# Two-layer hybrid mixer backbone with dense FFN and routed mixture-of-experts layer

A Trainium2 kernel in Tile, and a series of changes to it. Each change is traced through the code, then its result is given.

The kernel runs two mixer layers, a dense FFN and an eight-expert layer, then a final norm. Matmuls go through TensorE into PSUM pools, ScalarE and VectorE evacuate them, and many operands are split into high and low F32R parts that `mm3` multiplies. In the expert layer, `NBIG` = 4 experts run with 128 token slots through `load_e`, and four run with 64 through `load_raw`. There, each weight load that `prefetch` has not already made takes a staging tile from `slot32`, which first walks `first`, then rotates `ring` and drops names that `until` has expired; an overflow block under `tc.If` reruns `expert` for tokens beyond capacity. Semaphores come from the framework's tracking of tile accesses, and a tile waits for a slot of its tag until every access of the earlier holder is done.

## The inputs

The reference program's inputs, by name, type and shape:

~~~text
x: float32 [1, 256, 1024]
c: float32 [1, 1024]
ctx: float32 [1, 256, 1024]
c_ctx: float32 [1024]
w_mod: float32 [2, 1024, 6144]
b_mod: float32 [2, 6144]
g_norm1: float32 [2, 1024]
g_norm2: float32 [2, 1024]
w_in: float32 [2, 1024, 3104]
gla_w_dec_up: float32 [2, 2, 16, 128]
gla_b_dec: float32 [2, 2, 128]
gla_g_norm: float32 [2, 64]
diff_lambda: float32 [2, 4, 64]
diff_g_norm: float32 [2, 128]
na_rpb: float32 [2, 4, 15, 31]
w_out: float32 [2, 1024, 1024]
w_ffn_gate: float32 [1, 1024, 2816]
w_ffn_up: float32 [1, 1024, 2816]
w_ffn_down: float32 [1, 2816, 1024]
w_router: float32 [1, 1024, 8]
w_moe_gate: float32 [1, 8, 1024, 3584]
w_moe_up: float32 [1, 8, 1024, 3584]
w_moe_down: float32 [1, 8, 3584, 1024]
g_final: float32 [1024]
~~~

## The kernel

This version passes the check below. Parts that the changes do not touch are left out, as marked.

~~~python
import math
from contextlib import ExitStack
import numpy as np
import concourse.bass as bass
import concourse.tile as tile
from concourse import mybir
from concourse.bass import ds, ts
from concourse.masks import make_identity
from concourse._compat import with_exitstack
F32 = mybir.dt.float32
F32R = mybir.dt.float32r
U32 = mybir.dt.uint32
I32 = mybir.dt.int32
AF = mybir.ActivationFunctionType
ALU = mybir.AluOpType
AX = mybir.AxisListType
PSUM = bass.MemoryType.PSUM
P = 128
D = 1024
KD = 8
NL = 256
NT = 512
FD = 2816
FE = 3584
NE = 8
EPS = 1e-6
PRI = 1
FILLS = "21011010111002110010110011100|11|11100021101|00|2101101110212121110|2".split("|")
PF = (1, 3)
NBIG = 4
FB = 896
FK = FB // 128
CAPS = [P] * NBIG + [P // 2] * (NE - NBIG)
LN_EXP = "natural_log_exp_and_others"
C_GQ, C_GV, C_GD, C_DQ, C_DK, C_DV, C_NQ, C_NK, C_NV = 0, 256, 768, 800, 1312, 1824, 2336, 2592, 2848
TAB = {}
TAB_N = 0
# ... lines 38 to 41 left out
TAB_C = TAB["triu"][0]
TAB_D = TAB["scF"][0] - TAB_C
def host_consts():
    t = np.zeros((P, TAB_N), np.float32)
    def put(name, v):
        o, n = TAB[name]
        t[:, o:o + n] = np.asarray(v, np.float32).reshape(-1, n)
# ... lines 49 to 84 left out
):
# ... lines 86 to 91 left out
    def f32(ap):
        return ap.bitcast(F32)
    const = ctx.enter_context(tc.tile_pool(name="const", bufs=1))
    ident = const.tile([P, P], F32, name="ident")
    make_identity(nc, ident)
    ones = const.tile([P, P], F32, name="ones")
    nc.vector.memset(ones, 1.0)
    eps_t = const.tile([P, 1], F32, name="eps_t")
    nc.vector.memset(eps_t, EPS)
    res = ctx.enter_context(tc.tile_pool(name="res", bufs=1))
    xT = res.tile([P, KD, NT], F32, name="xT")
    vT = const.tile([P, 2, P], F32, name="vT")
    modT = [const.tile([P, 48, 2], F32, name=f"modT{l}") for l in range(2)]
    Sz = const.tile([P, KD, 32], F32, name="Sz")
    nc.gpsimd.memset(Sz, 0.0)
    big = ExitStack()
    wk = big.enter_context(tc.tile_pool(name="wk", bufs=2))
    hp = big.enter_context(tc.tile_pool(name="hp", bufs=1))
    wp = big.enter_context(tc.tile_pool(name="wp", bufs=2))
    pmm = big.enter_context(tc.tile_pool(name="pmm", bufs=2, space=PSUM))
    ptp = big.enter_context(tc.tile_pool(name="ptp", bufs=2, space=PSUM))
    psc = big.enter_context(tc.tile_pool(name="psc", bufs=4, space=PSUM))
    def tmp(name):
        return wk.tile([P, 512], F32, tag="t", name=name, bufs=8)
    def bank(pool, name):
        return pool.tile([P, 512], F32, tag="b", name=name)
    def load_w(dram, kk, n):
        w32 = wp.tile([P, 2048], F32, tag="w32", name="w32", bufs=3)
        wh = wp.tile([P, 2048], F32R, tag="wh", name="wh", bufs=2)
        wl = wp.tile([P, 2048], F32R, tag="wl", name="wl", bufs=2)
# ... lines 122 to 128 left out
    def mm3(ps, stat, mov, first, last):
        (sh, sl), (mh, ml) = stat, mov
        mm(ps, lhsT=sh, rhs=mh, start=first, stop=False)
        mm(ps, lhsT=sh, rhs=ml, start=False, stop=False)
        mm(ps, lhsT=sl, rhs=mh, start=False, stop=last)
# ... lines 134 to 149 left out
    sp = sps.enter_context(tc.tile_pool(name="sp", bufs=14))
    xld = []
    for t in range(4):
        xld.append(sp.tile([P, D], F32, tag="ld", name="xld"))
        nc.sync.dma_start(xld[t], (x if t < 2 else ctxt)[0, (t % 2) * P:(t % 2) * P + P, :])
    ssq0 = const.tile([P, 4], F32, name="ssq0")
    for t in range(4):
        jk = wp.tile([P, 1024], F32, tag="wmod", name="sqj", bufs=3)
# ... lines 158 to 176 left out
    sc_e = const.tile([P, 16], F32, name="sc_e")
# ... lines 178 to 182 left out
    def mod_finish(l, c0, ps, n):
        row = tmp("mrow")
        act(row[:, :n], ps[:, :n], AF.Copy)
        pt = bank(ptp, "ptmod")
        nq = n // P
        for q in range(nq):
            nc.tensor.transpose(pt[:, q * P:(q + 1) * P], row[:, q * P:(q + 1) * P], ident)
        mt = modT[l][:, c0 // P:c0 // P + nq, :]
        nc.vector.reduce_sum(mt, pt[:, :n].rearrange("p (q g s) -> p q s g", g=4, s=32)[:, :, 0:2, :], axis=AX.X)
        tt(mt, mt, bmT[l][:, c0 // P:c0 // P + nq].unsqueeze(2).to_broadcast([P, nq, 2]), ALU.add)
    def mod_cols(l, c0, n, pool=None):
        ps = bank(psc, "psmod")
        for k0 in (0, 4):
            if pool:
                w32 = pool.tile([P, D], F32, tag="ld", name="wmod0")
            else:
                w32 = wp.tile([P, 1024], F32, tag="wmod", name="wmod", bufs=3)
# ... lines 200 to 206 left out
    Amod = const.tile([P, 2, 2, KD, 2], F32, name="Amod")
    def make_A(l, n, ks=(0, 2, 4, 6)):
        g = (g1T if n == 0 else g2T)[l]
        o = 8 if n == 0 else 32
        for k in ks:
            a = Amod[:, l, n, k:k + 2]
            nc.vector.tensor_scalar_add(a, modT[l][:, o + k:o + k + 2, :], 1.0)
            tt(a, a, g[:, k:k + 2].unsqueeze(2).to_broadcast([P, 2, 2]), ALU.mult)
    def sumsq(acc, k, W):
        sq = tmp("sq")
        dst = acc[0] if k == 0 else sq
        act(dst[:, :W], xT[:, k, :W], AF.Square)
        if k == KD - 1:
            acc.append(sq)
        elif k:
            tt(acc[0][:, :W], acc[0][:, :W], sq[:, :W], ALU.add)
    def norm_rstd(acc, W):
        ps = bank(psc, "psn")
        for i in range(2):
            mm(ps[:, :W], lhsT=ones, rhs=acc[i][:, :W], start=i == 0, stop=i == 1)
        r = tmp("rstd")
        act(r[:, :W], ps[:, :W], AF.Ln, bias=eps_t, scale=1.0 / D)
        act(r[:, :W], r[:, :W], AF.Exp, scale=-0.5)
        return r
    def h_tiles():
        return (hp.tile([P, KD, NT], F32R, tag="hH", name="hH"),
                hp.tile([P, KD, NT], F32R, tag="hL", name="hL"))
# ... lines 234 to 244 left out
    def tb(name, src=None, base=0):
        o, n = TAB[name]
        return (src if src is not None else tab)[:, o - base:o - base + n]
    flip = [0]
    def copy_bal(dst, src, scale=None):
        flip[0] ^= 1
        if flip[0]:
            act(dst, src, AF.Copy, scale=1.0 if scale is None else scale)
        elif scale is None:
            nc.vector.tensor_copy(dst, src)
        else:
            nc.vector.tensor_scalar_mul(dst, src, scale)
    def win(l, c0, n):
        return w_in[l, :, c0:c0 + n].rearrange("(k p) n -> p k n", p=P)
    class FirstProj:
        def __init__(self, l, W):
            self.l, self.W = l, W
        def load(self):
            g32 = tmp("g32")[:, :256]
            g = wk.tile([P, 512], F32R, tag="t", name="gdw", bufs=8)
# ... lines 265 to 271 left out
        def load_v(self):
            self.wv = load_w(win(self.l, C_GV, 256), KD, 256)
        def run(self, h, ks):
            for k in ks:
                for j in range(2):
                    mm(self.ps[0][:64, :], lhsT=self.ws[0][:, k, :], rhs=h[j][:, k, :], start=k == 0 and j == 0, stop=k == KD - 1 and j == 1)
                for i, wc in ((1, self.W), (2, NT)):
                    m0, w = (i - 1) * P, self.ws[1]
                    mm3(self.ps[i][:, :wc], (w[0][:, k, m0:m0 + P], w[1][:, k, m0:m0 + P]),
                        (h[0][:, k, :wc], h[1][:, k, :wc]), k == 0, k == KD - 1)
        def out(self, dsts):
            for i, (d, n) in enumerate(zip(dsts, (64, P, P))):
                copy_bal(d[:n], self.ps[i][:n, :d.shape[1]])
# ... lines 285 to 303 left out
    def proj_tok(l, h, c0, ncols, tiles, dst, w0=None):
        hH, hL = h
        for b0 in range(0, ncols, 256):
            w = w0 or load_w(win(l, c0 + b0, 256), KD, 256)
            for t in tiles:
                ps = bank(pmm, "psq")
                for k in range(KD):
                    mm3(ps[:, :256], (hH[:, k, t * P:(t + 1) * P], hL[:, k, t * P:(t + 1) * P]),
                        (w[0][:, k, :], w[1][:, k, :]), k == 0, k == KD - 1)
                copy_bal(dst[:, t, b0:b0 + 256], ps[:, :256])
    def gla(l, h, fp, gqk, gv, gg, qdt, kit, stl, fill):
        full = l == 0
        QW = NT if full else NL
# ... lines 317 to 343 left out
        for d in range(2):
# ... lines 345 to 361 left out
            dec = wk.tile([P, 8], F32, tag="gdec", name="gdec")
# ... lines 363 to 384 left out
            S = None
            st = {}
            us = {}
            for tp in ((2, 0) if d == 0 else (2, 0)):
# ... lines 389 to 399 left out
                for n in order:
# ... lines 401 to 411 left out
                    S = Sn
# ... lines 413 to 416 left out
        for t in qt:
            parts = []
            for d in range(2):
# ... lines 420 to 424 left out
                am = (wk.tile([P, 512], F32, tag="att", name="gat", bufs=4) if d == 0 else tmp("gatb")).rearrange("p (h n) -> p h n", n=P)
# ... lines 426 to 432 left out
        for t in qt:
# ... lines 434 to 448 left out
            ss = wk.tile([P, 4], F32, tag="gss", name="gss")
# ... lines 450 to 458 left out
    def gla_mix(l, gg, mixH, mixL):
        for t in range(4 if l == 0 else 2):
            pt = bank(ptp, "pto")
            for j in range(2):
                nc.tensor.transpose(pt[:, j * P:(j + 1) * P], gg[:, t, j * P:(j + 1) * P], ident)
            pv = pt[:, :256].rearrange("p (j n) -> p j n", n=P)
            cs = slice(t * P, (t + 1) * P)
            act(mixH[:, 0:2, cs], pv, AF.Copy, scale=ggT[l])
            stt(mixL[:, 0:2, cs], pv, ggT[l], f32(mixH[:, 0:2, cs]), op0=ALU.mult, op1=ALU.subtract)
    def softmax_rows(ps, W, nsum, pe, col):
        mx = wk.tile([P, 1], F32, tag="mx", name="mx", bufs=6)
        nc.vector.tensor_reduce(mx, ps[:, :W], axis=AX.X, op=ALU.max, negate=True)
        act(pe[:, :W], ps[:, :W], AF.Exp, bias=mx, accum_out=nsum[:, col:col + 1])
    def transpose_keys(dst, qi, src, nk):
        pt = bank(ptp, "ptp")
        for kc in range(nk):
            nc.tensor.transpose(pt[:, kc * P:(kc + 1) * P], src[:, kc * P:(kc + 1) * P], ident)
        for j in range(0, nk, 2):
            copy_bal(dst[j // 2][:, :, qi * P:(qi + 1) * P],
                     pt[:, j * P:(j + 2) * P].rearrange("p (k n) -> p k n", n=P))
    def scores(name, q, k, W, q0, k0):
        ps = [bank(psc, name) for _ in range(2)]
        for m in range(2):
            r = slice(64 * m, 64 * m + 64)
            mm(ps[m][:, :W], lhsT=q[r, q0:q0 + P], rhs=k[r, k0:k0 + W], start=True, stop=True)
        return ps
    def rope(z, h0):
        pr = bank(psc, "psr")
        for j in range(2):
            mm(pr[:, j * NL:(j + 1) * NL], lhsT=tb("rot"), rhs=z[:, h0 + j, :NL], start=True, stop=True)
        t1 = tmp("rt1").rearrange("p (j n) -> p j n", n=NL)
        t2 = tmp("rt2").rearrange("p (j n) -> p j n", n=NL)
        tt(t1, z[:, h0:h0 + 2, :NL], tb("cos").unsqueeze(1).to_broadcast([P, 2, NL]), ALU.mult)
        tt(t2, pr.rearrange("p (j n) -> p j n", n=NL), tb("sin").unsqueeze(1).to_broadcast([P, 2, NL]), ALU.mult)
        tt(z[:, h0:h0 + 2, :NL], t1, t2, ALU.add)
    def diff(l, dq, dk, dv, heads, fill):
        for h in heads:
            for s in range(2 if l == 0 else 1):
                k0 = 0 if s == 0 else NL
                W = NT - k0
                nk = W // P
                aT = [wk.tile([P, 512], F32, tag="att", name="aT", bufs=4).rearrange("p (k n) -> p k n", n=NL)
                      for _ in range(nk // 2)]
                for qi in range(2):
                    pe = []
                    sm = wk.tile([P, 2], F32, tag="sm", name="sm", bufs=4)
# ... lines 505 to 527 left out
    def na_bias_load(l):
        nb = zp.tile([P, 2, 4, 4, 64], F32, tag="z5", name="nbias")
        base = rpb[l]
        for qi in range(2):
            for rr in range(2):
                for h in range(4):
                    src = bass.AP(base.tensor, base.offset + h * 465 + (4 + 2 * qi + rr) * 31 - 48,
                                  [[1, 64], [31, 4], [1, 64]])
                    nc.gpsimd.dma_start(nb[64 * rr:64 * rr + 64, qi, h], src)
        return nb
# ... lines 538 to 547 left out
    def na(l, nq, nk_, nv, bias, fill):
        began = False
        for s in range(2 if l == 0 else 1):
            k0 = 0 if s == 0 else NL
            W = NT - k0
            nk = W // P
            for hp_ in range(2):
                aTs = [[wk.tile([P, 512], F32, tag="att", name="nT", bufs=4).rearrange("p (k n) -> p k n", n=NL)
                        for _ in range(nk // 2)] for _ in range(2)]
                for qi in range(2):
                    ps2 = scores("psn_", nq[:, hp_], nk_[:, hp_], W, s * NL + qi * P, k0)
                    for hh in range(2):
# ... lines 560 to 562 left out
                        sm = wk.tile([P, 2], F32, tag="sm", name="smn", bufs=4)
# ... lines 564 to 579 left out
    def residual(ps, l, g0, m, W):
        for s in range(W // NL):
            cs = slice(s * NL, s * NL + NL)
            stt(xT[:, m, cs], ps[:, cs], modT[l][:, g0 + m, s:s + 1], xT[:, m, cs], op0=ALU.mult, op1=ALU.add)
    def mixer(l, h, fp, fill):
        nonlocal zp
        W = NT if l == 0 else NL
        zs = ExitStack()
        zr = ExitStack()
        zp = zs.enter_context(tc.tile_pool(name="zp", bufs=1, reuse_waits="tile"))
        zq = zr.enter_context(tc.tile_pool(name="zq", bufs=1, side="right", reuse_waits="tile"))
        gqk = zp.tile([P, W + NT], F32, tag="z0", name="gqk")
        gv = zp.tile([P, 4, 256], F32, tag="z1", name="gv")
        gg = zp.tile([P, W // P, 256], F32, tag="z2", name="gg")
        dq = zp.tile([P, 4, W], F32, tag="dq", name="dq")
        qdt = zp.tile([P, 2, W], F32, tag="z3", name="qdt")
        st0 = zp.tile([P, 7, 256], F32, tag="z5", name="st0")
        dk = zq.tile([P, 4, NT], F32, tag="dk", name="dk")
        dv = zq.tile([P, 4, NT], F32, tag="dv", name="dv")
        kit = zq.tile([P, 2, W], F32, tag="z4", name="kit")
        st1 = zq.tile([P, 7 if l == 0 else 6, 256], F32, tag="z6", name="st1")
# ... lines 601 to 617 left out
        nq = zp.tile([P, 2, W], F32, tag="z0", name="nq")
        nk_ = zp.tile([P, 2, NT], F32, tag="z3", name="nk")
        nv = zp.tile([P, 4, 256], F32, tag="z1", name="nv")
# ... lines 621 to 628 left out
        mH = hp.tile([P, KD, NT], F32R, tag="hH", name="mH")
        mL = hp.tile([P, KD, NT], F32R, tag="hL", name="mL")
        def split(ks):
            for k in ks:
                sv = dq[:, k - 2, :W] if k < 6 else nq[:, k - 6, :W]
                act(mH[:, k, :W], sv, AF.Copy)
                tt(mL[:, k, :W], sv, f32(mH[:, k, :W]), ALU.subtract)
# ... lines 636 to 656 left out
    def ffn(h, fill):
        hH, hL = h
        fs = ExitStack()
        fp = fs.enter_context(tc.tile_pool(name="fp", bufs=12))
        acc = None
        for f0, f1 in ((0, 12), (12, 22)):
            gs = []
            for fb in range(f0, f1, 2):
                wg = load_w(wf_g[0, :, fb * P:(fb + 2) * P].rearrange("(k p) n -> p k n", p=P), KD, 256)
                wu = load_w(wf_u[0, :, fb * P:(fb + 2) * P].rearrange("(k p) n -> p k n", p=P), KD, 256)
                for fi in range(2):
# ... lines 668 to 676 left out
                    gh = fp.tile([P, NT], F32R, tag="gh", name="gh")
                    gl = fp.tile([P, NT], F32R, tag="gl", name="gl")
# ... lines 679 to 696 left out
    def filler(todo, plan):
        plan = list(plan)
        def fill():
            for _ in range(int(plan.pop(0)) if plan else 0):
                if todo:
                    todo.pop(0)()
        return fill
    def pool(name, bufs=1, **kw):
        return ctx.enter_context(tc.tile_pool(name=name, bufs=bufs, reuse_waits="tile", **kw))
# ... lines 706 to 709 left out
    def open_ring():
        nonlocal mr32, wr, tab2
        mr32 = pool("mr32", 1, side="right")
        wr = mr32.tile([P, KD, 32], F32, name="wr")
        nc.gpsimd.memset(wr, 0.0)
        nc.gpsimd.dma_start(wr[:, :, 0:NE], w_router[0].rearrange("(k p) e -> p k e", p=P))
        tab2 = mr32.tile([P, TAB_D], F32, name="tab2")
        nc.gpsimd.dma_start(tab2, k_tab[:, TAB_C:TAB_C + TAB_D])
    def ring_tile(nm):
        return mr32.tile([P, 2048], F32, tag=nm, name="e32")
    def convert(i, w32, dram, kk, n, pl):
        wh = pl.tile([P, 2048], F32R, tag="wh", name="eh")
        wl = pl.tile([P, 2048], F32R, tag="wl", name="el")
# ... lines 723 to 738 left out
    def prefetch(i):
        nonlocal mpr
        if i == 0:
            mpr = pool("mpr", 2, side="right")
        ready[i] = convert(i, ring_tile(f"r{i}"), wm_g[0, 0, i * 512:(i + 1) * 512, 0:512].rearrange("(k p) n -> p k n", p=P), 4, 512, mpr)
# ... lines 744 to 751 left out
    def start_mods(k0):
        mod_cols(0, P * k0, 256, sp)
        mod_cols(0, D + P * k0, 256, sp)
# ... lines 755 to 766 left out
    lamc = const.tile([P, 2], F32, name="lamc")
# ... lines 768 to 770 left out
    lsum = const.tile([P, 4], F32, name="lsum")
# ... lines 772 to 777 left out
    gdl = const.tile([P, 2], F32, name="gdl")
# ... lines 779 to 781 left out
    tabp = big.enter_context(tc.tile_pool(name="tabp", bufs=1))
    tab = tabp.tile([P, TAB_C], F32, name="tab")
    nc.sync.dma_start(tab, k_tab[:, 0:TAB_C])
    mskF = tabp.tile([P, 2, P], U32, name="mskF")
    nc.sync.dma_start(mskF, k_mask)
    todo = [lambda j=j: mod_cols(0, 256 * j, 256) for j in range(8, 24)]
    todo += [lambda j=j: mod_cols(1, 256 * j, 256) for j in range(24)]
    acc = mixer(0, h, fp, filler(todo, FILLS[0]))
    make_A(0, 1)
# ... lines 791 to 796 left out
    acc = ffn(h, filler(todo, FILLS[2]))
    tc.keep_in_program_order(nc.scalar.preload_act_table_set(LN_EXP))
    make_A(1, 0)
    fill = filler(todo, FILLS[3])
# ... lines 801 to 820 left out
    mp = pool("mp")
    mpc = pool("mpc")
    mp2 = pool("mp2")
    mpw = pool("mpw")
    mp3 = pool("mp3")
    pgu = pool("pgu", 1, space=PSUM)
    pdn = pool("pdn", 1, space=PSUM)
    pmt = pool("pmt", 2, space=PSUM)
    slots = {"w": lambda: mpw.tile([P, 2048], F32, tag="w32", name="e32"),
             "c": lambda: mpc.tile([P, 2048], F32, tag="w32", name="e32"),
             "mh": lambda: mpr.tile([P, 2048], F32, tag="wh", name="e32"),
             "ml": lambda: mpr.tile([P, 2048], F32, tag="wl", name="e32"),
             "ch": lambda: mpc.tile([P, 2048], F32, tag="wh", name="e32"),
             "cl": lambda: mpc.tile([P, 2048], F32, tag="wl", name="e32"),
             "xm": lambda: mp.tile([P, 2048], F32, tag="xeL1", name="e32"),
             "xh": lambda: mp.tile([P, 2048], F32, tag="xeH0", name="e32"),
             "xl": lambda: mp.tile([P, 2048], F32, tag="xeL0", name="e32"),
             "xt": lambda: mp2.tile([P, 2048], F32, tag="xtk", name="e32"),
             "y": lambda: mp2.tile([P, 2048], F32, tag="y", name="e32"),
             "xc": lambda: xT[:, :, NL:NT]}
    first = ["r0", "r1", "r2", "w", "c", "r0", "r1", "xh", "xl", "xt", "y", "r2", "xc"]
    ring = ["w", "c", "r0", "r1", "xh", "xl", "xt", "y", "r2", "xc"]
    until = {"xc": 36, "xt": 42, "y": 42, "xh": 62, "xl": 62}
    htH = mp.tile([P, 2, D], F32R, name="htH")
    htL = mp.tile([P, 2, D], F32R, name="htL")
    S = mp.tile([P, 2, NE, P], F32R, name="S")
    gates = mp.tile([P, 2, NE], F32, name="gates")
    posm = mp.tile([P, 2, NE], F32, name="posm")
    lg = mp.tile([P, 2, NE], F32, name="lg")
    sel = mp.tile([P, 2, NE], F32, name="sel")
    sc1 = mp.tile([P, 4], F32, name="sc1")
    cnt = mp.tile([P, NE], F32, name="cnt")
    posp = mp.tile([P, 2, NE], F32, name="posp")
    gatp = mp.tile([P, 2, NE], F32, name="gatp")
    perm = mp.tile([P, NE, NE], F32, name="perm")
    base = mp.tile([P, NE], F32, name="base")
    ordi = mp.tile([P, NE], I32, name="ordi")
    cnti = mp.tile([P, 1], I32, name="cnti")
    ssq = mp.tile([P, 2], F32, name="ssq")
    rank = mp2.tile([P, 2, NE, 2, NE], F32, name="rank")
    lgT = mp2.tile([P, NL], F32, name="lgT")
    plg = bank(pmt, "plg")
    for k in range(KD):
        g = 32 * (k % 4)
        mm(plg[g:g + 32, :NL], lhsT=wr[:, k, :], rhs=xT[:, k, NL:NT], start=k < 4, stop=k >= 4, skip_group_check=True)
    act(lgT, plg[:, :NL], AF.Copy)
    plt = bank(pmt, "plt")
    for t in range(2):
        nc.tensor.transpose(plt[:, t * P:(t + 1) * P], lgT[:, t * P:(t + 1) * P], ident)
    hts = []
    hpt = []
    for q in range(2):
        for t in range(2):
            if q == 0:
                hpt.append(pgu.tile([P, 2, 512], F32, tag="pg" if t == 0 else "pu", name="pht"))
            pt = hpt[t][:, q]
            for k in range(4):
                nc.tensor.transpose(pt[:, k * P:(k + 1) * P], xT[:, 4 * q + k, NL + t * P:NL + (t + 1) * P], ident)
            hts.append((t, slice(q * 512, (q + 1) * 512), pt))
    nc.vector.reduce_sum(lg, plt[:, 0:2 * P].rearrange("p (t g s) -> p t s g", g=4, s=32)[:, :, 0:NE, :], axis=AX.X)
    a0 = lg.unsqueeze(2).to_broadcast([P, 2, NE, NE])
# ... lines 882 to 888 left out
    def split_h(i0, n):
        for t, cs, pt in hts[i0:i0 + n]:
            tc.keep_in_program_order(act(htH[:, t, cs], pt, AF.Copy))
            tc.keep_in_program_order(tt(htL[:, t, cs], pt, f32(htH[:, t, cs]), ALU.subtract))
    split_h(0, 1)
    ppos = bank(pmt, "ppos")
    mm(ppos[:, 0:16], lhsT=tb("triu", tab2, TAB_C), rhs=sel.rearrange("p t e -> p (t e)"), start=True, stop=False,
       skip_group_check=True)
    mm(ppos[:, 8:16], lhsT=ones, rhs=sel[:, 0, :], start=False, stop=True, skip_group_check=True)
    stt(posm, ppos[:, 0:16].rearrange("p (t e) -> p t e", e=NE), 1.0, sel, op0=ALU.add, op1=ALU.mult)
    def onehots(e0, n, pos):
        return tt(S[:, :, e0:e0 + n, :], tb("iota", tab2, TAB_C).rearrange("p (a b n) -> p a b n", a=1, b=1).to_broadcast([P, 2, n, P]),
           pos[:, :, e0:e0 + n].unsqueeze(3).to_broadcast([P, 2, n, P]), ALU.is_equal)
    def onehots_twice():
        n = NE - NBIG
        it = tb("iota", tab2, TAB_C)[:, 0:P // 2].rearrange("p (a b n) -> p a b n", a=1, b=1).to_broadcast([P, n, 2, P // 2])
        for t in range(2):
            tt(S[:, t, NBIG:NE, :].rearrange("p e (d n) -> p e d n", d=2), it,
               posp[:, t, NBIG:NE].rearrange("p (e a b) -> p e a b", a=1, b=1).to_broadcast([P, n, 2, P // 2]), ALU.is_equal)
# ... lines 908 to 916 left out
    xtk = mp2.tile([P, 2, D], F32, tag="xtk", name="xtk")
    ga2b, y32, gfb, ga2s = xT[:, 0:4, NL:NT], xT[:, 4:8, NL:NT], xT[:, 0:4, 0:NL], xT[:, 6:8, 0:NL]
    def part(ap, o):
        return ap[:, 2 * o:2 * o + 2]
    def half(ap):
        return ap.rearrange("p (a n) -> p a n", n=NL)
    def order_experts():
# ... lines 924 to 927 left out
        key = mp.tile([P, NE], F32, name="key")
        nc.vector.tensor_copy(key, cnt)
        nc.vector.memset(key[:, 0:1], 2.0 * NL)
        rk = mp.tile([P, NE, 2, NE], F32, name="rk")
# ... lines 932 to 936 left out
        rank1 = mp.tile([P, NE], F32, name="rank1")
# ... lines 938 to 941 left out
        for src, dst in ((posm, posp), (gates, gatp)):
            w = mp.tile([P, 2, NE, NE], F32, tag="pw", name="pw")
# ... lines 944 to 946 left out
    def order_index():
        i8 = tb("iota", tab2, TAB_C)[:, 0:NE]
        capr = tb("cap", tab2, TAB_C)
        w = mp.tile([P, 2, NE, NE], F32, tag="pw", name="pw")
        o = mp.tile([P, NE], F32, name="o")
# ... lines 952 to 957 left out
        over = mp.tile([P, NE], F32, name="over")
        tt(over, cnt, base, ALU.subtract)
        ov = mp.tile([P, 1], F32, name="ov")
# ... lines 961 to 964 left out
    def load_order():
        for p in range(1, NE):
            which[p] = nc.values_load(ordi[0:1, p:p + 1], engines=(mybir.EngineType.SP,), min_val=0, max_val=NE - 1)
    def add_x():
        for t in range(2):
            for q in range(2):
                pt = bank(pmt, "pxt")
                for k in range(4):
                    nc.tensor.transpose(pt[:, k * P:(k + 1) * P], xT[:, 4 * q + k, t * P:(t + 1) * P], ident)
                cs = slice(q * 512, (q + 1) * 512)
                tt(xtk[:, t, cs], xtk[:, t, cs], pt, ALU.add)
    def row_bc(dst, col):
        for q in range(2):
            pt = bank(pmt, "pbc")
            for k in range(4):
                mm(pt[:, k * P:(k + 1) * P], lhsT=col(4 * q + k).to_broadcast([P, P]), rhs=ident, start=True, stop=True)
            copy_bal(part(dst, q), half(pt))
    def slot32(i):
        if i < len(first):
            nm = first[i]
        else:
            nm = ring.pop(0)
            while i >= until.get(nm, i + 1):
                nm = ring.pop(0)
            ring.append(nm)
        return slots[nm]() if nm in slots else ring_tile(nm)
    def load_e(dram, kk, n):
        i = n_load[0]
        n_load[0] += 1
        wh, wl = ready[i] if i in ready else convert(i, slot32(i), dram, kk, n, (mpr, mpr, mpc)[i % 3])
        return wh.rearrange("p (k n) -> p k n", n=n), wl.rearrange("p (k n) -> p k n", n=n)
    def xe_tiles(g):
        return [mp.tile([P, KD, 256], F32R, tag=f"xe{c}{g}", name=f"xe{c}") for c in "HL"]
    def gather(sl, n, xe, o=0):
        for m in range(0, KD, 2):
            for part, (src, dst) in enumerate(((htH, xe[0]), (htL, xe[1]))):
                pt = bank(pmt, "pga")
                for mi in range(2):
                    for t in range(2):
                        mm(pt[:, mi * n:(mi + 1) * n], lhsT=src[:, t, (m + mi) * P:(m + mi + 1) * P], rhs=sl(t),
                           start=t == 0, stop=t == 1)
                pv = pt[:, :2 * n].rearrange("p (m n) -> p m n", n=n)
                if part == 0:
                    act(dst[:, m:m + 2, o:o + n], pv, AF.Copy)
                else:
                    nc.vector.tensor_copy(dst[:, m:m + 2, o:o + n], pv)
        return xe
    def gather_small():
        n = (NE - NBIG) * (P // 2)
        xs = mp.tile([P, KD, n], F32, tag="xeH1", name="xs")
        for m in range(0, KD, 2):
            pt = bank(pmt, "pga")
            for mi in range(2):
                for i, (src, t) in enumerate(((htH, 0), (htL, 0), (htH, 1), (htL, 1))):
                    mm(pt[:, mi * n:(mi + 1) * n], lhsT=src[:, t, (m + mi) * P:(m + mi + 1) * P],
                       rhs=S[:, t, NBIG:NE, 0:P // 2], start=i == 0, stop=i == 3)
            copy_bal(xs[:, m:m + 2, :], pt.rearrange("p (m n) -> p m n", n=n))
        return xs
    def gate_up(w_ap, xe, j, ps):
        for half in range(2):
            w = load_e(w_ap[half * 512:(half + 1) * 512, j * 512:(j + 1) * 512].rearrange("(k p) n -> p k n", p=P), 4, 512)
            for k in range(4):
                mm3(ps, (xe[0][:, 4 * half + k, :], xe[1][:, 4 * half + k, :]), (w[0][:, k, :], w[1][:, k, :]),
                    half == 0 and k == 0, half == 1 and k == 3)
        return ps
    def act_mul(pg, pu):
        g = mp2.tile([P, 512], F32, tag="eg", name="eg", bufs=2)
        act(g, pg, AF.Silu)
        tt(g, g, pu, ALU.mult)
        return g
    def g_T(g):
        pt = bank(pmt, "pgt")
        for q in range(4):
            nc.tensor.transpose(pt[:, q * P:(q + 1) * P], g[:, q * P:(q + 1) * P], ident)
        gh = mp2.tile([P, 4, P], F32R, tag="gth", name="gth", bufs=2)
        gl = mp2.tile([P, 4, P], F32R, tag="gtl", name="gtl", bufs=2)
        pv = pt.rearrange("p (q n) -> p q n", n=P)
        act(gh, pv, AF.Copy)
        tt(gl, pv, f32(gh), ALU.subtract)
        return gh, gl
    NJ = FE // 512
    def down(w_ap, gt, j, pds):
        for half in range(2):
            w = load_e(w_ap[j * 512 + half * 256:j * 512 + (half + 1) * 256, :].rearrange("(k p) n -> p k n", p=P), 2, D)
            for k in range(2):
                q = 2 * half + k
                for (sh, mh, a, z) in ((0, 0, True, False), (0, 1, False, False), (1, 0, False, True)):
                    for o in range(2):
                        mm(pds[o], lhsT=gt[sh][:, q, :], rhs=w[mh][:, k, o * 512:(o + 1) * 512],
                           start=a and j == 0 and q == 0, stop=z and j == NJ - 1 and q == 3)
    def down_cols(w_ap, gt, pds, o):
        r0 = (NJ - 1) * 512
        w = load_e(w_ap[r0:r0 + 512, o * 512:(o + 1) * 512].rearrange("(k p) n -> p k n", p=P), 4, 512)
        for q in range(4):
            mm3(pds[o], (gt[0][:, q, :], gt[1][:, q, :]), (w[0][:, q, :], w[1][:, q, :]), False, q == 3)
    def scatter_pre(Sf, gate_col):
        pt = bank(pmt, "pst")
        for t in range(2):
            nc.tensor.transpose(pt[:, t * P:(t + 1) * P], f32(Sf(t)), ident)
        for t in range(2):
            mm(pt[:, 256:257], lhsT=f32(Sf(t)), rhs=gate_col(t), start=t == 0, stop=t == 1)
        ST = mp2.tile([P, 256], F32R, tag="ST", name="ST", bufs=2)
        nc.vector.tensor_copy(ST, pt[:, 0:256])
        gs = mp.tile([P, 1], F32, tag="gs", name="gs", bufs=2)
        nc.vector.tensor_copy(gs, pt[:, 256:257])
        return ST, gs, mp2.tile([P, 2, D], F32R, tag="y", name="yHL")
    def scatter_half(sc, pds, o, first=False):
        ST, gs, yHL = sc
        yo = part(y32, o)
        cs = slice(o * 512, (o + 1) * 512)
        yH, yL = yHL[:, 0, cs], yHL[:, 1, cs]
        stt(yo, half(pds[o]), gs, part(ga2b, o), op0=ALU.mult, op1=ALU.mult)
        act(half(yH), yo, AF.Copy)
        tt(half(yL), yo, half(f32(yH)), ALU.subtract)
        for t in range(2):
            py = bank(pmt, "py")
            mm(py, lhsT=ST[:, t * P:(t + 1) * P], rhs=yH, start=True, stop=False)
            mm(py, lhsT=ST[:, t * P:(t + 1) * P], rhs=yL, start=False, stop=True)
            if first:
                copy_bal(xtk[:, t, cs], py)
            else:
                tt(xtk[:, t, cs], xtk[:, t, cs], py, ALU.add)
    def expert(xe, wg, wu, wd, Sf, gate_col, tail, hooks=None, first=False, end=None):
        pds = None
        prev = None
        pgs, pus = [pgu.tile([P, 2, 512], F32, tag=tag, name=tag) for tag in ("pg", "pu")]
        for j in range(NJ):
            pg = gate_up(wg, xe, j, pgs[:, j % 2])
            if prev is not None:
                gt = g_T(prev)
            elif tail:
                tail[0]()
            pu = gate_up(wu, xe, j, pus[:, j % 2])
            g = act_mul(pg, pu)
            if prev is not None:
                if pds is None:
                    pds = [pdn.tile([P, 512], F32, tag=f"pd{o}", name="pd") for o in range(2)]
                down(wd, gt, j - 1, pds)
            elif tail:
                tail[1]()
            prev = g
            for f in (hooks or {}).get(j, ()):
                f()
        last = []
        def t0():
            last.append(g_T(prev))
        def t1():
            if end:
                tc.keep_in_program_order(nc.scalar.preload_act_table_set(LN_EXP))
                sc = scatter_pre(Sf, gate_col)
                new_xg()
                for o in range(2):
                    down_cols(wd, last[0], pds, o)
                    scatter_half(sc, pds, o)
                    end(o)
                return
            down(wd, last[0], NJ - 1, pds)
            sc = scatter_pre(Sf, gate_col)
            for o in range(2):
                scatter_half(sc, pds, o, first)
        return t0, t1
    def load_raw(dram, kk, n):
        i = n_load[0]
        n_load[0] += 1
        w32 = slot32(i)
        assert len(w32.shape) == 2
        wv = w32[:, :kk * n].rearrange("p (k n) -> p k n", n=n)
        nc.sync.dma_start(wv, dram)
        return wv
    def expert_small(xs, wg, wu, wd, e, tail, hooks, end=None):
        H = P // 2
        xv = xs[:, :, (e - NBIG) * H:(e - NBIG + 1) * H]
        pd = [None]
        HB = FB // 2
        NB = FE // FB
        def g_Ts(g):
            pt = bank(pmt, "pgt")
            for q in range(FK):
                nc.tensor.transpose(pt[:, q * H:(q + 1) * H], g[0:H, q * P:(q + 1) * P], ident[0:H, 0:H])
            gt = mp2.tile([P, FK, H], F32, tag="gts", name="gts")
            copy_bal(gt, pt[:, 0:FK * H].rearrange("p (q n) -> p q n", n=H))
            return gt
        def down_s(gt, j):
            if pd[0] is None:
                pd[0] = pdn.tile([P, 512], F32, tag=f"pd{e % 2}", name="pds")
            for q0 in range(0, FK, 2):
                kn = min(2, FK - q0)
                r0 = j * FB + q0 * P
                w = load_raw(wd[r0:r0 + kn * P, :].rearrange("(k p) n -> p k n", p=P), kn, D)
                for k in range(kn):
                    q = q0 + k
                    for o in range(2):
                        mm(pd[0][H * o:H * o + H, :], lhsT=gt[:, q, :], rhs=w[:, k, o * 512:(o + 1) * 512],
                           start=j == 0 and q == 0, stop=j == NB - 1 and q == FK - 1, skip_group_check=True)
        prev = None
        for j in range(NB):
            if e == NBIG and j == 1:
                ring.extend(["mh", "ml", "mh", "ml", "ch", "cl", "xm"])
            ps = pgu.tile([P, 2, 512], F32, tag=("pg", "pu")[j % 2], name="pgs")
            for c in range(KD // 2):
                ws = [load_raw(w_ap[c * 256:(c + 1) * 256, j * FB:(j + 1) * FB].rearrange("(k p) n -> p k n", p=P), 2, FB)
                      for w_ap in (wg, wu)]
                for k in range(2):
                    kk = 2 * c + k
                    for b in range(2):
                        for o in range(2):
                            mm(ps[H * o:H * o + H, b, 0:HB], lhsT=xv[:, kk, :], rhs=ws[o][:, k, b * HB:(b + 1) * HB],
                               start=kk == 0, stop=kk == KD - 1, skip_group_check=True)
                if c == 1:
                    if prev is not None:
                        gt = g_Ts(prev)
                    elif tail:
                        tail[0]()
            g = mp2.tile([P, FB], F32, tag="es", name="es")
            for b in range(2):
# ... lines 1180 to 1182 left out
            if prev is not None:
                down_s(gt, j - 1)
            elif tail:
                tail[1]()
            prev = g
            for f in (hooks or {}).get(j, ()):
                f()
        last = []
        def t0():
            last.append(g_Ts(prev))
        def t1():
            if end:
                tc.keep_in_program_order(nc.scalar.preload_act_table_set(LN_EXP))
                new_xg()
            down_s(last[0], NB - 1)
            pt = bank(pmt, "pst")
            for t in range(2):
                nc.tensor.transpose(pt[:, t * P:(t + 1) * P], f32(S[:, t, e, :]), ident)
            for t in range(2):
                mm(pt[:, 256:257], lhsT=f32(S[:, t, e, :]), rhs=gatp[:, t, e:e + 1], start=t == 0, stop=t == 1)
            ST = mp2.tile([P, 256], F32, tag="ST", name="STs", bufs=2)
            nc.vector.tensor_copy(ST, pt[:, 0:256])
            gs = mp.tile([P, 1], F32, tag="gs", name="gs", bufs=2)
            nc.vector.tensor_copy(gs, pt[:, 256:257])
            yo = part(y32, e % 2)
            stt(yo, half(pd[0]), gs, ga2s, op0=ALU.mult, op1=ALU.mult)
            keep = tc.keep_in_program_order if end else lambda i: i
            pys = {}
            if end:
                spare = [pgu.tile([P, 2, 512], F32, tag=tag, name="py") for tag in ("pg", "pu")]
            for t in range(2):
                for o in range(2):
                    py = spare[o][:, t] if end else bank(pmt, "py")
                    mm(py, lhsT=ST[H * o:H * o + H, t * P:(t + 1) * P], rhs=yo[H * o:H * o + H], start=True, stop=True)
                    pys[t, o] = py
                for o in range(2):
                    cs = slice(o * 512, (o + 1) * 512)
                    keep(tt(xtk[:, t, cs], xtk[:, t, cs], pys[t, o], ALU.add))
            if end:
                end()
        return t0, t1
    xg = None
    def new_xg():
        nonlocal xg
        xg = mp.tile([P, 2, D], F32, tag="xeH0", name="xg")
    ssq4 = mp.tile([P, 2, 2], F32, name="ssq4")
    junk = xT[:, 4:6, 0:NL]
    def squares():
        for t in range(2):
            for o in range(2):
                act(junk, half(xtk[:, t, o * 512:(o + 1) * 512]), AF.Square, accum_out=ssq4[:, t, o:o + 1])
        for t in range(2):
            for o in range(2):
                cs = slice(o * 512, (o + 1) * 512)
                tc.keep_in_program_order(tt(half(xg[:, t, cs]), half(xtk[:, t, cs]), part(gfb, o), ALU.mult))
    def finish():
        tt(ssq, ssq4[:, :, 0], ssq4[:, :, 1], ALU.add)
        act(ssq, ssq, AF.Ln, bias=eps_t, scale=1.0 / D)
        act(ssq, ssq, AF.Exp, scale=-0.5)
        for t in range(2):
            for o in range(2):
                cs = slice(o * 512, (o + 1) * 512)
                xo = xg[:, t, cs]
                if o == 0:
                    act(xo, xo, AF.Copy, scale=ssq[:, t:t + 1])
                else:
                    nc.vector.tensor_scalar_mul(xo, xo, ssq[:, t:t + 1])
                (nc.scalar if o == 0 else nc.sync).dma_start(out[0, t * P:(t + 1) * P, cs], xo)
    def gather_at(e, n, xe, o=0):
        return gather(lambda t: S[:, t, e:e + n, :].rearrange("p e n -> p (e n)"), n * P, xe, o)
    xes = {}
    x01 = xe_tiles(1)
    gather_at(0, 1, x01)
    def gather_pair():
        xes[2] = gather_at(2, 2, xe_tiles(0))
    def gather_rest():
        xes[NBIG] = gather_small()
    def stack_ga2():
        for o in range(2):
            hs = slice(64 * o, 64 * o + 64)
            nc.vector.tensor_copy(ga2s[hs], part(ga2b, o)[hs])
    plan = {(0, 1): [order_experts], (0, 2): [order_index, lambda: onehots(1, 1, posp)], (0, 4): [lambda: gather_at(1, 1, x01, P), load_order],
            (0, 6): [lambda: row_bc(ga2b, lambda k: modT[1][:, 40 + k, 0:1])],
            (1, 1): [lambda: onehots(2, 2, posp)], (1, 4): [gather_pair],
            (2, 3): [add_x], (2, 5): [stack_ga2],
            (3, 1): [onehots_twice], (3, 4): [gather_rest],
            (4, 3): [lambda: row_bc(gfb, lambda k: gfT[:, k:k + 1])]}
    tail = None
    for e in range(NE):
        if e == 0:
            ws = [w[0, 0] for w in (wm_g, wm_u, wm_d)]
        else:
            ws = [w[0, ds(which[e], 1)].rearrange("o a b -> (o a) b") for w in (wm_g, wm_u, wm_d)]
        hooks = {j: f for (ee, j), f in plan.items() if ee == e}
        if e >= NBIG:
            tail = expert_small(xes[NBIG], *ws, e, tail, hooks, squares if e == NE - 1 else None)
            continue
        xe, h = (x01, e * P) if e < 2 else (xes[2], (e - 2) * P)
        xv = (xe[0][:, :, h:h + P], xe[1][:, :, h:h + P])
        gt_ = gates if e == 0 else gatp
        tail = expert(xv, *ws, lambda t, e=e: S[:, t, e, :], lambda t, e=e, g=gt_: g[:, t, e:e + 1], tail, hooks, e == 0)
    tail[0]()
    tail[1]()
    finish()
    ring[:] = [nm for nm in ring if nm in ("w", "c", "r0", "r1", "r2")]
    cv = nc.values_load(cnti[0:1, 0:1], min_val=0, max_val=NL)
    with tc.If(cv > 0):
        pc = mp3.tile([P, 2], F32, name="pc")
        gc = mp3.tile([P, 2], F32, name="gc")
        bc = mp3.tile([P, 1], F32, name="bc")
        S2 = mp3.tile([P, 2, P], F32R, name="S2")
        xe2 = xe_tiles(1)
        for blk in range(2):
            with tc.For_i(0, NE, 1) as ei:
# ... lines 1297 to 1300 left out
                for t in range(2):
                    ts_(S2[:, t, :], tb("iota", tab2, TAB_C), pc[:, t:t + 1], None, op0=ALU.is_equal)
                gather(lambda t: S2[:, t, :], P, xe2)
                xv = (xe2[0][:, :, 0:P], xe2[1][:, :, 0:P])
                sq_ = lambda w: w[0, ds(ei, 1)].rearrange("o a b -> (o a) b")
                for f in expert(xv, sq_(wm_g), sq_(wm_u), sq_(wm_d), lambda t: S2[:, t, :], lambda t: gc[:, t:t + 1], None):
                    f()
        new_xg()
        squares()
        finish()
_INS = ['x', 'c', 'ctx', 'c_ctx', 'w_mod', 'b_mod', 'g_norm1', 'g_norm2', 'w_in', 'gla_w_dec_up', 'gla_b_dec',
        'gla_g_norm', 'diff_lambda', 'diff_g_norm', 'na_rpb', 'w_out', 'w_ffn_gate', 'w_ffn_up', 'w_ffn_down',
        'w_router', 'w_moe_gate', 'w_moe_up', 'w_moe_down', 'g_final']
_OUTS = [((1, 256, 1024), 'float32')]
def kernel(**inputs):
# ... lines 1316 to 1324 left out
    for name, v in vals.items():
        a = _np.ascontiguousarray(v)
        arrays[f"in_{name}_dram"] = a
        args.append(nc.dram_tensor(f"in_{name}_dram", a.shape, _mybir.dt.from_np(a.dtype), kind="ExternalInput").ap())
    for i, (shape, dtype) in enumerate(_OUTS):
        dt = _mybir.dt.from_np(_np.dtype(dtype))
        args.append(nc.dram_tensor(f"out_{i}_dram", shape, dt, kind="ExternalOutput").ap())
# ... lines 1332 to 1337 left out
~~~

## The check

Each version is built for the chip and then run in the instruction-level simulator with its race detector on. The run must end, and the outputs must be finite and agree with the reference within bounds. A version can fail by a data race (a PSUM bank conflict among them), a semaphore race, a deadlock, NaN or inf, wrong values, a read of memory that it has not written, or a refusal by the build. The simulator fills memory that was never written with NaN and refuses most reads of bytes that still belong to an earlier tile. Tile gives a tile its slot at its first write; tiles of one tag take their slots in the order in which the code first writes them, while other ready work may be reordered; a deadlock over slots is found when the kernel is built.

## Change 1, to the kernel above

~~~diff
--- before.py
+++ after.py
@@ -1159,7 +1159,7 @@
         prev = None
         for j in range(NB):
             if e == NBIG and j == 1:
-                ring.extend(["mh", "ml", "mh", "ml", "ch", "cl", "xm"])
+                ring.extend(["xm"])
             ps = pgu.tile([P, 2, 512], F32, tag=("pg", "pu")[j % 2], name="pgs")
             for c in range(KD // 2):
                 ws = [load_raw(w_ap[c * 256:(c + 1) * 256, j * FB:(j + 1) * FB].rearrange("(k p) n -> p k n", p=P), 2, FB)
@@ -1284,7 +1284,6 @@
     tail[0]()
     tail[1]()
     finish()
-    ring[:] = [nm for nm in ring if nm in ("w", "c", "r0", "r1", "r2")]
     cv = nc.values_load(cnti[0:1, 0:1], min_val=0, max_val=NL)
     with tc.If(cv > 0):
         pc = mp3.tile([P, 2], F32, name="pc")
~~~

The change adds only "xm" to `ring` at expert `NBIG`, leaving out the six `mpr` and `mpc` entries, and deletes the line that cuts `ring` down before the overflow block. Two things are to be checked: whether every reader of `x01` in tag `xeL1` precedes the first "xm" tile, and whether no name that `slot32` takes from `ring` under `tc.If` shares a tag with the live `xe2`.

`gate_up` of experts 0 and 1 reads `x01`, whose low half has `mp` tag `xeL1`; its last `mm3` is in expert 1 at `j` = 6. A full expert makes 42 loads, so the `ring.extend` comes after 4 × 42 + 8 = 176 loads. `ring` then holds r1, r2, w, c, r0, and "xm" is first taken at load 181, in expert 4. Every reader of `x01` is traced earlier, so this place holds.

Four small experts add 48 loads each, so `tc.If` opens at load 360. Six names have rotated for 184 loads, which leaves r0 next and "xm" after it. `xe2 = xe_tiles(1)` takes `xeL1`, a tag with one slot, and `gather` writes it before `expert` loads anything.

Load 361, `half` = 1 of the first `gate_up`, takes "xm". Its DMA needs the `xeL1` slot, which is freed only after all reads of `xe2[1]`. Those reads include the `mm3` calls of this same `half`, and they need the weights of load 361. Each waits for the other, which is a deadlock.

Verdict: it deadlocks.

Result: the version deadlocked.

~~~text
DeadlockException: Deadlock detected!
Tile e32_13358 (needed by I-13361, InstDMACopy from kernel.py::730) is waiting for a slot of tag 'xeL1' of pool 'mp' (bufs=1); all of that tag's slots are held by xeL_13271.
If the tiles on a line above must be live at the same time, raise bufs= for their tag or give some of them another tag.
  line 1331, in kernel: with _tile.TileContext(nc) as tc:
~~~

## Change 2, to the kernel above

~~~diff
--- before.py
+++ after.py
@@ -828,11 +828,6 @@
     pmt = pool("pmt", 2, space=PSUM)
     slots = {"w": lambda: mpw.tile([P, 2048], F32, tag="w32", name="e32"),
              "c": lambda: mpc.tile([P, 2048], F32, tag="w32", name="e32"),
-             "mh": lambda: mpr.tile([P, 2048], F32, tag="wh", name="e32"),
-             "ml": lambda: mpr.tile([P, 2048], F32, tag="wl", name="e32"),
-             "ch": lambda: mpc.tile([P, 2048], F32, tag="wh", name="e32"),
-             "cl": lambda: mpc.tile([P, 2048], F32, tag="wl", name="e32"),
-             "xm": lambda: mp.tile([P, 2048], F32, tag="xeL1", name="e32"),
              "xh": lambda: mp.tile([P, 2048], F32, tag="xeH0", name="e32"),
              "xl": lambda: mp.tile([P, 2048], F32, tag="xeL0", name="e32"),
              "xt": lambda: mp2.tile([P, 2048], F32, tag="xtk", name="e32"),
@@ -1158,8 +1153,6 @@
                            start=j == 0 and q == 0, stop=j == NB - 1 and q == FK - 1, skip_group_check=True)
         prev = None
         for j in range(NB):
-            if e == NBIG and j == 1:
-                ring.extend(["mh", "ml", "mh", "ml", "ch", "cl", "xm"])
             ps = pgu.tile([P, 2, 512], F32, tag=("pg", "pu")[j % 2], name="pgs")
             for c in range(KD // 2):
                 ws = [load_raw(w_ap[c * 256:(c + 1) * 256, j * FB:(j + 1) * FB].rearrange("(k p) n -> p k n", p=P), 2, FB)
@@ -1284,7 +1277,6 @@
     tail[0]()
     tail[1]()
     finish()
-    ring[:] = [nm for nm in ring if nm in ("w", "c", "r0", "r1", "r2")]
     cv = nc.values_load(cnti[0:1, 0:1], min_val=0, max_val=NL)
     with tc.If(cv > 0):
         pc = mp3.tile([P, 2], F32, name="pc")
~~~

The change removes five entries from `slots`, the `ring.extend` that used them at expert `NBIG`, and the line that filters `ring` before the overflow block. Two things are to be checked: whether the small experts' `load_raw` tiles can rotate through the names left in `ring` with each tile's readers ahead of its reuse, and whether `until` has emptied `ring` of all but "w", "c", "r0", "r1", "r2" before `tc.If`.

`load_raw` takes one name per load. By load 67 `ring` is down to "w", "c", "r0", "r1", "r2", each with a one-slot tag of its own: `w32` in `mpw`, `w32` in `mpc`, and three in `mr32`. A `c` step loads a pair and its matmuls follow before the next pair; `down_s` loads one tile and multiplies it before the next load. A name returns after five loads, so load 166 (`c` = 0) shares its slot with load 171 (`c` = 2), and the `c` = 0 matmuls stand between. Those need no later load, so the slot always comes free.

`slot32` drops "xc" at load 42, "xt" and "y" at load 48, "xh" and "xl" at load 67. With the `ring.extend` gone, only `ring.append(nm)` refills the list, so no removed name is ever looked up. At load 360 `ring` is a rotation of the five names, exactly what the deleted filter would keep. None draws on `mp`, where `xe2` and `xg` live, or on `mp2`, where `xtk` lives.

Verdict: it passes the check.

Result: the version passed the check.

## Change 3, on top of change 2

~~~diff
--- before.py
+++ after.py
@@ -1015,7 +1015,8 @@
                        rhs=S[:, t, NBIG:NE, 0:P // 2], start=i == 0, stop=i == 3)
             copy_bal(xs[:, m:m + 2, :], pt.rearrange("p (m n) -> p m n", n=n))
         return xs
-    def gate_up(w_ap, xe, j, ps):
+    def gate_up(w_ap, xe, j, tag):
+        ps = pgu.tile([P, 512], F32, tag=tag, name=tag)
         for half in range(2):
             w = load_e(w_ap[half * 512:(half + 1) * 512, j * 512:(j + 1) * 512].rearrange("(k p) n -> p k n", p=P), 4, 512)
             for k in range(4):
@@ -1082,14 +1083,13 @@
     def expert(xe, wg, wu, wd, Sf, gate_col, tail, hooks=None, first=False, end=None):
         pds = None
         prev = None
-        pgs, pus = [pgu.tile([P, 2, 512], F32, tag=tag, name=tag) for tag in ("pg", "pu")]
         for j in range(NJ):
-            pg = gate_up(wg, xe, j, pgs[:, j % 2])
+            pg = gate_up(wg, xe, j, "pg")
             if prev is not None:
                 gt = g_T(prev)
             elif tail:
                 tail[0]()
-            pu = gate_up(wu, xe, j, pus[:, j % 2])
+            pu = gate_up(wu, xe, j, "pu")
             g = act_mul(pg, pu)
             if prev is not None:
                 if pds is None:
~~~

The change makes `gate_up` take a fresh one-bank `pgu` tile per call, in place of halves of two-bank tiles that `expert` made once. Two things are to be checked: whether `act_mul` has read each `pg` and `pu` tile before the next one of its tag is written, and whether the one-bank tiles share their tags safely with the two-bank tiles of `hpt` and `expert_small`.

`pgu` has one slot for "pg" and one for "pu". In `expert` the order for each `j` is `gate_up` into "pg", `gate_up` into "pu", then `act_mul`, whose `act(g, pg, AF.Silu)` and `tt(g, g, pu, ALU.mult)` are the only readers of the two tiles. The next "pg" tile is first written in iteration `j` + 1, or in the next expert after `j` = 6. The readers need only work already traced, so they finish without it, and `g_T` and `down` work from `g` in SBUF. Both slots are therefore freed each iteration.

A tag's slot has the size of its largest tile. `hpt` and `expert_small` still ask for `[P, 2, 512]`, so each slot stays two banks; `pgu` 4, `pdn` 2 and `pmt` 2 make the eight banks that the Trainium skill's PSUM page gives. `split_h` reads `hpt` to make `htH` and `htL`, which `gather_at(0, 1, x01)` consumes ahead of the expert loop. Expert 4 writes its "pg" tile after expert 3's last `act_mul`. A `[P, 512]` F32 output fills one bank, and its first matmul has `start` set.

Verdict: it passes the check.

Result: the version passed the check.

## Change 4, on top of change 2

~~~diff
--- before.py
+++ after.py
@@ -1199,20 +1199,18 @@
             nc.vector.tensor_copy(gs, pt[:, 256:257])
             yo = part(y32, e % 2)
             stt(yo, half(pd[0]), gs, ga2s, op0=ALU.mult, op1=ALU.mult)
-            keep = tc.keep_in_program_order if end else lambda i: i
-            pys = {}
-            if end:
-                spare = [pgu.tile([P, 2, 512], F32, tag=tag, name="py") for tag in ("pg", "pu")]
             for t in range(2):
+                pys = []
                 for o in range(2):
-                    py = spare[o][:, t] if end else bank(pmt, "py")
+                    py = bank(pmt, "py")
                     mm(py, lhsT=ST[H * o:H * o + H, t * P:(t + 1) * P], rhs=yo[H * o:H * o + H], start=True, stop=True)
-                    pys[t, o] = py
+                    pys.append(py)
                 for o in range(2):
                     cs = slice(o * 512, (o + 1) * 512)
-                    keep(tt(xtk[:, t, cs], xtk[:, t, cs], pys[t, o], ALU.add))
+                    tt(xtk[:, t, cs], xtk[:, t, cs], pys[o], ALU.add)
             if end:
-                end()
+                for o in range(2):
+                    end(o)
         return t0, t1
     xg = None
     def new_xg():
@@ -1220,14 +1218,11 @@
         xg = mp.tile([P, 2, D], F32, tag="xeH0", name="xg")
     ssq4 = mp.tile([P, 2, 2], F32, name="ssq4")
     junk = xT[:, 4:6, 0:NL]
-    def squares():
+    def square(o):
         for t in range(2):
-            for o in range(2):
-                act(junk, half(xtk[:, t, o * 512:(o + 1) * 512]), AF.Square, accum_out=ssq4[:, t, o:o + 1])
-        for t in range(2):
-            for o in range(2):
-                cs = slice(o * 512, (o + 1) * 512)
-                tc.keep_in_program_order(tt(half(xg[:, t, cs]), half(xtk[:, t, cs]), part(gfb, o), ALU.mult))
+            xo = half(xtk[:, t, o * 512:(o + 1) * 512])
+            act(junk, xo, AF.Square, accum_out=ssq4[:, t, o:o + 1])
+            tt(half(xg[:, t, o * 512:(o + 1) * 512]), xo, part(gfb, o), ALU.mult)
     def finish():
         tt(ssq, ssq4[:, :, 0], ssq4[:, :, 1], ALU.add)
         act(ssq, ssq, AF.Ln, bias=eps_t, scale=1.0 / D)
@@ -1268,7 +1263,7 @@
             ws = [w[0, ds(which[e], 1)].rearrange("o a b -> (o a) b") for w in (wm_g, wm_u, wm_d)]
         hooks = {j: f for (ee, j), f in plan.items() if ee == e}
         if e >= NBIG:
-            tail = expert_small(xes[NBIG], *ws, e, tail, hooks, squares if e == NE - 1 else None)
+            tail = expert_small(xes[NBIG], *ws, e, tail, hooks, square if e == NE - 1 else None)
             continue
         xe, h = (x01, e * P) if e < 2 else (xes[2], (e - 2) * P)
         xv = (xe[0][:, :, h:h + P], xe[1][:, :, h:h + P])
@@ -1298,7 +1293,8 @@
                 for f in expert(xv, sq_(wm_g), sq_(wm_u), sq_(wm_d), lambda t: S2[:, t, :], lambda t: gc[:, t:t + 1], None):
                     f()
         new_xg()
-        squares()
+        for o in range(2):
+            square(o)
         finish()
 _INS = ['x', 'c', 'ctx', 'c_ctx', 'w_mod', 'b_mod', 'g_norm1', 'g_norm2', 'w_in', 'gla_w_dec_up', 'gla_b_dec',
         'gla_g_norm', 'diff_lambda', 'diff_g_norm', 'na_rpb', 'w_out', 'w_ffn_gate', 'w_ffn_up', 'w_ffn_down',
~~~

The change has the last small expert take its `py` banks from `pmt`, replaces `squares` by a per-half `square(o)`, and drops `keep_in_program_order` from the adds and `xg` products. Two things are to be checked: whether four `py` tiles pass through two `pmt` slots with each add ahead of its slot's reuse, and whether `square` reads `xtk` only after its adds without the program-order constraint.

`bank` uses the one tag "b", and `pmt` has two slots. In the last `t1` the first writes run "pst", then `py` for `t` = 0 with `o` = 0 and 1, then `py` for `t` = 1. "pst" is released by the copies into `ST` and `gs`, both traced ahead of the first `py`. The two adds of `t` = 0 read their `py` tiles before the matmuls of `t` = 1 write the next two, and those adds need only `xtk` and matmuls fed from `ST` and `yo` in SBUF. Four tiles therefore pass through two slots with no circle.

Each add writes `xtk[:, t, cs]`, and all four are traced before `end(o)`. `square` reads the same bytes, so the tracked read-after-write dependency orders it, with or without `keep_in_program_order`. `junk` is `xT[:, 4:6, 0:NL]`, disjoint from `gfb` at `xT[:, 0:4, 0:NL]` and `ga2s` at `xT[:, 6:8, 0:NL]`. Two calls with two `t` each write all four `ssq4` columns and all four quarters of `xg` that `finish` reads.

Verdict: it passes the check.

Result: the version passed the check.

## Change 5, to the kernel above

~~~diff
--- before.py
+++ after.py
@@ -1159,7 +1159,7 @@
         prev = None
         for j in range(NB):
             if e == NBIG and j == 1:
-                ring.extend(["mh", "ml", "mh", "ml", "ch", "cl", "xm"])
+                ring.extend(["xm"])
             ps = pgu.tile([P, 2, 512], F32, tag=("pg", "pu")[j % 2], name="pgs")
             for c in range(KD // 2):
                 ws = [load_raw(w_ap[c * 256:(c + 1) * 256, j * FB:(j + 1) * FB].rearrange("(k p) n -> p k n", p=P), 2, FB)
~~~

The change adds only "xm" to `ring` at expert `NBIG`, leaving out the six entries that draw on the `wh` and `wl` tags of `mpr` and `mpc`. Two things are to be checked: whether `x01`'s tile in tag `xeL1` has had its last read before the first "xm" tile is written, and whether `ring` is free of "xm" when `xe2` is live in the overflow block.

`x01` has its low half in `mp` tag `xeL1`, one slot, and its last reader is the `gate_up` of expert 1 at `j` = 6. The extension stands at expert 4, `j` = 1, after 4 × 42 + 8 = 176 loads. Five names are ahead of "xm", so it is first taken at load 181, the `wu` tile of `c` = 2. All reads of `x01` come earlier in the code and need nothing from that load. "xm" then returns every six loads, and each pair's matmuls, or those of one `down_s` load, stand before the next load, so its own reuse is ordered too.

The small experts add 4 × 48 loads, so the count is 360 when `finish()` has been traced. The last "xm" is load 355, in `down_s(gt, j - 1)` of expert 7 at `j` = 3, and that call's matmuls read it. `ring` is then r0, xm, r1, r2, w, c, and the retained `ring[:] = [nm for nm in ring if nm in ("w", "c", "r0", "r1", "r2")]` removes "xm". Under `tc.If` only `xe2` uses `xeL1`, after the load 355 tile is released.

Verdict: it passes the check.

Result: the version passed the check.
